# A change to a kernel

A Trainium2 kernel in raw Bass. Each change is traced through the code before it is run; then its result is given, and at the end why.

## The inputs

From the reference program:

~~~python
D_MODEL = 1024
BATCH = 1
SEQ = 256
DEPTH = 1
CHUNK = 64
N_META = 16
BLOCK = math.gcd(N_META, CHUNK)
N_MIXERS = 2
N_LAYERS_A = (DEPTH + N_MIXERS - 1) // N_MIXERS
N_LAYERS_B = DEPTH // N_MIXERS
EPS = 1e-6
D_FF = 2816
A_HEADS = 8
A_DK = D_MODEL // 2 // A_HEADS
A_DV = D_MODEL // A_HEADS
A_CONV = 4
A_QK = A_HEADS * A_DK
A_V = A_HEADS * A_DV
A_COLS = 2 * A_QK + 2 * A_V + 2 * A_HEADS
B_HEADS = 8
B_DK = 128
B_DV = D_MODEL // B_HEADS
B_F = B_HEADS * B_DK
B_I = B_HEADS * B_DV
B_COLS = 2 * B_F + 2 * B_I
DEPTH_2 = 2
N_A_LAYERS = DEPTH_2 // 2
N_B_LAYERS = DEPTH_2 - N_A_LAYERS
NEG_INF = -1e30
GDN_QK_HEADS = 8
GDN_V_HEADS = 16
GDN_HEAD_DIM = 128
GDN_QK_DIM = GDN_QK_HEADS * GDN_HEAD_DIM
GDN_V_DIM = GDN_V_HEADS * GDN_HEAD_DIM
GDN_CONV_DIM = 2 * GDN_QK_DIM + GDN_V_DIM
GDN_IN_DIM = GDN_CONV_DIM + GDN_V_DIM + 2 * GDN_V_HEADS
GDN_CONV_WIDTH = 4
GDN_CHUNK = 64
SWA_Q_HEADS = 16
SWA_KV_HEADS = 4
SWA_GROUP = SWA_Q_HEADS // SWA_KV_HEADS
SWA_WINDOW = 128
def setup_inputs(seed=0):
    out = dict(first_inputs(seed))
    for name, value in second_inputs(seed + 1).items():
        if name != "x":
            out[name + "_2"] = value
    return out
def setup_inputs(seed=0):
    import zlib
    import numpy as np
    out = dict(_drawn_inputs(seed))
    spreads = {}
    factors = {'a_conv_b': 3.451,
     'a_norm_w_2': 4.205,
     'a_out_norm_w_2': 6.774,
     'kv_norm_w_2': 8.0,
     'b_norm_w_2': 8.0,
     'b_sinks_2': 197.091,
     'ffn_norm_w_2': 4.184,
     'ffn_conv_b_2': 4.063,
     'final_norm_w_2': 22.533,
     'rel_bias_table_2': 3.201}
    for name, (base, spread) in spreads.items():
        noise = np.random.default_rng([zlib.crc32(name.encode()), seed]).standard_normal(out[name].shape)
        drawn = base * np.exp(spread * noise) if base else spread * noise
        out[name] = jnp.asarray(drawn.astype(out[name].dtype))
    for name, factor in factors.items():
        out[name] = (out[name] * factor).astype(out[name].dtype)
    return out
~~~

## The kernel

This version passes the check below. Parts that the changes do not touch are left out, as marked.

~~~python
from contextlib import ExitStack
import concourse.bass as bass
import numpy as np
from concourse import mybir
F32 = mybir.dt.float32
F32R = mybir.dt.float32r
ALU = mybir.AluOpType
ACT = mybir.ActivationFunctionType
AX = mybir.AxisListType
P = 128
D = 1024
DC = D // P
SEQ = 256
META = 16
TM = SEQ + META
# ... lines 16 to 21 left out
GDN_V = 16
# ... lines 23 to 27 left out
SLOTS = 4
# ... lines 29 to 56 left out
class Steps:
    def __init__(self, sem, names):
        self.sem, self.names, self.at = sem, list(names), 0
    def prime(self, eng):
        eng.sem_inc(self.sem, len(self.names))
    def done(self, instruction, name):
        assert self.names[self.at % len(self.names)] == name, (self.names[self.at % len(self.names)], name)
        self.at += 1
        instruction.then_inc(self.sem, 1)
    def past(self, name):
        return self.sem, len(self.names) + self.names.index(name) + 1
    def wait(self, eng, it, name, back=0):
        n = len(self.names)
        eng.wait_ge(self.sem, (it + (1 - back)) * n + self.names.index(name) + 1)
class Stage:
    def __init__(self, name, weights, iters, units, banks, T, rhs, off=0, look=None, wide=None):
        self.name, self.weights, self.iters, self.units = name, weights, iters, units
        self.banks, self.T, self.rhs, self.off = banks, T, rhs, off
        self.look = look if look is not None else len(banks)
        self.groups = 1 + max(g for u in units for g, _ in u)
        self.first_k = {g: min(k for u in units for q, k in u if q == g) for g in range(self.groups)}
        self.last_k = {g: max(k for u in units for q, k in u if q == g) for g in range(self.groups)}
        self.unit_of = {g: max(n for n, u in enumerate(units) if any(q == g for q, _ in u)) for g in range(self.groups)}
        self.at = [sum(len(u) for u in units[:n]) for n in range(len(units))]
        self.wide = wide
# ... lines 82 to 86 left out
def whole(groups, ks=DC):
# ... lines 88 to 91 left out
        at = 0
# ... lines 93 to 96 left out
def program(nc, a):
    with ExitStack() as ctx:
# ... lines 99 to 128 left out
        mean = sb("mean", [P, P])
        R = row("R")
        RC = row("RC", (P, 4))
        ACC = row("ACC")
        TP = [row(f"tp{i}", (P, 3 + TM)) for i in range(2)]
# ... lines 134 to 143 left out
        SQB, CV, SG, PR, SC = (buf[i:i + 2] for i in range(0, 10, 2))
        CONV = CV + SG
        spare = work + 10 * TM * 4 + 64
        spare_size = work + work_size - spare
        XH, XL = carve(xreg, xreg_size, XH=([P, DC, TM], F32R), XL=([P, DC, TM], F32R))
        gains = {n: vec[:, VEC[n]:VEC[n] + DC] for n in ("g0", "g1", "g2", "g3", "g4", "g5", "ga", "gkv", "gb", "gf0",
                                                        "gf1", "gfin")}
        def v(name, i):
            return vec[:, VEC[name] + i:VEC[name] + i + 1] if isinstance(i, int) else vec[:, bass.ds(VEC[name] + i, 1)]
        ident = cst[:, C_ID:C_ID + P]
        eps = scratch[:, 0:1]
        bank = [ctx.enter_context(nc.psum_tensor(f"bank{i}", [P, 512], F32)) for i in range(8)]
        AH, AL = carve(big, big_size, AH=([P, FC, TM], F32R), AL=([P, FC, TM], F32R))
        YG, SQ = carve(ext, ext_size, YG=([P, DC, TM], F32), SQ=([P, DC, TM], F32))
# ... lines 158 to 160 left out
        wd_d, x_d, xt_d = (nc.dram_tensor(n, (P, 1024), F32, kind="Internal").ap() for n in ("wd_d", "x_d", "xt_d"))
        bias_d = nc.dram_tensor("bias_d", (16, 16, 3 * P), F32, kind="Internal").ap()
        X, A = (XH, XL), (AH, AL)
# ... lines 164 to 171 left out
        up1 = stage("up1", a["w_up1"], 11, up_units, [0, 1, 2, 3], TM, X, wide=[4, 5, 6, 7])
        down1 = stage("down1", a["w_down1"], 4, down_units, [2, 3], TM, A)
# ... lines 174 to 177 left out
        MH, ML = carve(ext + 8704, ext_size - 8704, mMH=([P, DC, SEQ], F32R), mML=([P, DC, SEQ], F32R))
        mout0 = stage("mout0", a["w_mout"][0:1], 1, [[(g, 2 * u + k) for g in range(4) for k in (0, 1)] for u in range(SLOTS)],
                      [0, 0, 1, 1], SEQ, (MH, ML))
        mout1 = stage("mout1", a["w_mout"][1:2], 1, whole(4), [2, 3, 0, 1], SEQ, (MH, ML))
        up2 = stage("up2", a["w_up2"], 11, up_units, [0, 1, 2, 3], SEQ, X, wide=[4, 5, 6, 7])
        down2 = stage("down2", a["w_down2"], 4, down_units, [2, 3], SEQ, A)
# ... lines 184 to 190 left out
        YL, = carve(ext, ext_size, YL=([P, 16, SEQ], F32R))
        YH, = carve(ext + 32768, 16384, YH=([P, 16, SEQ], F32R))
# ... lines 193 to 196 left out
        gout1 = stage("gout1", a["w_gout"][2:4], 2, cut(2, (8, 8)), [2, 3], SEQ, (YH, YL))
# ... lines 198 to 200 left out
        BH, BL, BT, OH = carve(ext, ext_size, BH=([P, DC, SEQ], F32R), BL=([P, DC, SEQ], F32R),
# ... lines 202 to 207 left out
        so1 = stage("so1", a["w_so"][1:2], 1, whole(4), [6, 7, 2, 3], SEQ, (OH, OL))
        up4 = stage("up4", a["w_up4"], 11, up_units, [0, 1, 2, 3], SEQ, X)
        down4 = stage("down4", a["w_down4"], 4, down_units, [2, 3], SEQ, A)
        for st in stages:
# ... lines 212 to 222 left out
        s_h0 = [sem(f"s_h0_{i}") for i in range(1 + DC // 2)]
# ... lines 224 to 231 left out
        s_tmp = sem("s_tmp")
# ... lines 233 to 245 left out
        def warm(eng, func):
            eng.activation(scratch[:, 1:2], scratch[:, 0:1], func)
# ... lines 248 to 293 left out
        def split_lo(eng, st, it, u):
            s, n = u % SLOTS, len(st.units[u])
            eng.wait_ge(s_hi[s], turn(st, it, u) + 1)
            eng.tensor_tensor(WL[s][:, 0:n, :], raw[s][:, 0:n, :], WH[s][:, 0:n, :].bitcast(F32),
                              ALU.subtract).then_inc(s_lo[s], 1)
# ... lines 299 to 305 stand in the diff
                return c.order[kind]
# ... lines 307 to 321 stand in the diff
                            item[1](eng, 0, u - item[0])
            def body(it, last, first):
                for u in range(U):
# ... lines 325 to 344 stand in the diff
                            item[1](eng, it - 1, u - item[0] + U)
            start = 0
            if st.wide is not None:
                opening()
                start = 1
            elif st.iters > 1 and (hooks or max(lags) > 0):
# ... lines 351 to 360 left out
        def multiply_opening(eng, st, n):
            (hi, lo), T, G = st.rhs, st.T, st.groups
            for u in range(SLOTS):
# ... lines 364 to 367 left out
                for j in (0, 1):
# ... lines 369 to 378 left out
                    for g in range(G):
                        mm = eng.matmul(bank[st.wide[g]][:, 0:T], WH[u][:, 2 * g + j, :], xl, start=False,
                                        stop=k == DC - 1)
                mm.then_inc(s_pe[u], 1)
# ... lines 383 to 392 stand in the diff
                    eng.wait_ge(s_ev, group(st, it, g) + 5 - st.look)
                if g == 0 and rhs_wait:
# ... lines 395 to 400 left out
        def keep_warm(eng, n):
            for _ in range(n):
                eng.matmul(bank[7][:, 0:P], mean[:, :], ones[:, :], start=True, stop=True)
        def multiply(eng, st, hooks=None, rhs_wait=None):
            def body(it, first):
                for u in range(len(st.units)):
                    if first and hooks and u in hooks:
                        hooks[u](eng)
                    multiply_unit(eng, st, it, u, rhs_wait if first else None)
            if st.wide is not None:
# ... lines 411 to 421 stand in the diff
                    with eng.Fori(2, st.iters) as it:
                        body(it, False)
                return
            first = bool(hooks or rhs_wait)
            if first:
                body(0, True)
            if st.iters - first:
# ... lines 429 to 432 left out
        class Norm:
            pass
        def starts(T):
            return (0, P) if T == SEQ else (0, P, T - P)
        class Root(Norm):
            def __init__(self, b, T):
# ... lines 439 to 448 stand in the diff
            def inverse(self, eng):
                eng.wait_ge(s_rt, self.i)
                eng.reciprocal(RC[:, 0:len(self.at)], RC[:, 0:len(self.at)]).then_inc(s_rc, 1)
            def spread(self, eng):
                eng.wait_ge(s_rc, self.i)
                for i, t in enumerate(self.at):
                    mm = eng.transpose(self.b[:, t:t + P], RC[:, i:i + 1].to_broadcast([P, P]), ident)
                mm.then_inc(s_sp, 1)
            def spread_done(self, eng):
                eng.wait_ge(s_sp, self.i)
        def norm_before(gain, T, h_from):
# ... lines 460 to 465 left out
            def high(eng, c):
                o.h(eng, c)
                eng.activation(XH[:, c, 0:T], H[:, c, o.off:TM], ACT.Identity, bias=0.0,
                               scale=gains[gain][:, c:c + 1]).then_inc(s_xh, 1)
            def square(eng, c):
                o.h(eng, c)
                eng.activation(SQ[:, c, 0:T], H[:, c, o.off:TM], ACT.Square).then_inc(s_sq, 1)
            def act(eng):
                for c in range(DC):
                    high(eng, c)
                    square(eng, c)
# ... lines 477 to 481 left out
            def add(eng, c):
                if c == 0:
                    return
                eng.wait_ge(s_sq, o.sq + c + 1)
                if c > 1:
                    eng.wait_ge(s_ss, o.ss + c - 1)
                eng.tensor_tensor(ACC[:, 0:T], (SQ[:, 0, 0:T] if c == 1 else ACC[:, 0:T]), SQ[:, c, 0:T],
                                  ALU.add).then_inc(s_ss, 1)
            def pe(eng):
                eng.wait_ge(s_ss, o.ss + DC - 1)
                o.stat(eng)
            def copy(eng):
                o.spread_done(eng)
                eng.activation(R[:, 0:T], bank[3][:, 0:T], ACT.Copy).then_inc(s_r, 1)
# ... lines 496 to 502 stand in the diff
        def norm_streamed(st, which=0):
            o = Root(4, SEQ)
            o.r, n_r[0] = n_r[0], n_r[0] + 1
            T, G = SEQ, st.groups
# ... lines 507 to 512 stand in the diff
                eng.activation(R[:, 0:T], bank[4][:, 0:T], ACT.Copy).then_inc(s_r, 1)
            o.pe, o.rstd = pe, rstd
            o.rhs = lambda eng, i=which: lambda k: st.dv.wait(eng, k // G, f"low{i}_{k % G}")
            o.ready = lambda eng: eng.wait_ge(s_r, o.r + 1)
            return o
        def norm_after(st, T):
            o = Root(3, T)
            o.h0, n_h[0] = n_h[0], n_h[0] + DC
# ... lines 521 to 539 stand in the diff
            return o
        primed = []
# ... lines 542 to 547 left out
        class UpSteps:
# ... lines 549 to 558 left out
            def scale(self, eng, it, u):
# ... lines 560 to 563 left out
                dst = (CV if u % 2 == 0 else SC)[u // 2][:, 0:T]
# ... lines 565 to 570 left out
            def prod(self, eng, it, u):
# ... lines 572 to 577 left out
            def high(self, eng, it, u):
                b, T = u // 2, self.st.T
                if u % 2:
                    self.prods.wait(eng, it, f"prod{b}")
# ... lines 582 to 589 left out
            def rhs_wait(self, eng):
                def wait(k):
                    if k == 0:
                        self.lows.wait(eng, self.st.iters - 3, "low1")
                    elif k >= FC - 4:
                        self.lows.wait(eng, k // 2, f"low{k % 2}")
                return wait
        class ConvUpSteps(UpSteps):
# ... lines 598 to 610 left out
            def scale(self, eng, it, u):
# ... lines 612 to 614 left out
                self.taps.wait(eng, it, f"tap0_{(u - 2) % 4}", back=int(u < 2))
                group_done(eng, st, it, u)
                leave(st, it, u, eng.tensor_tensor(TP[u % 2][:, 3:3 + T], bank[st.banks[u]][:, 0:T], R[:, 0:T],
# ... lines 618 to 637 stand in the diff
                if u % 2 == 0:
                    self.taps.wait(eng, it, f"tap0_{u}")
                    self.silus.done(eng.activation(SG[b][:, 0:T], CV[b][:, 0:T], ACT.Silu), f"silu{b}")
            def prod(self, eng, it, u):
                b, T = u // 2, self.st.T
                if u % 2:
                    self.taps.wait(eng, it, f"tap0_{u}")
                    self.silus.wait(eng, it, f"silu{b}")
                    self.prods.done(eng.tensor_tensor(PR[b][:, 0:T], SG[b][:, 0:T], SC[b][:, 0:T], ALU.mult),
                                    f"prod{b}")
        class NormedSteps:
            def __init__(self, st, gain, factor, m0=0):
                self.st, self.gain, self.factor, self.m0 = st, gain, factor, m0
                G = st.groups
# ... lines 652 to 658 stand in the diff
                eng.wait_ge(s_ms, n_ms[0])
            def dve(self, eng, it, u):
                st, T = self.st, self.st.T
                for g in range(self.G):
                    if st.unit_of[g] == u:
                        m = it * self.G + g + self.m0
                        self.ac.wait(eng, it, f"sq{g | 1 if st is mout0 else g}")
# ... lines 666 to 671 stand in the diff
            def act(self, eng, it, u):
                st, T = self.st, self.st.T
                for g in range(self.G):
                    if st.unit_of[g] == u:
                        group_done(eng, st, it, g)
                        self.dv.wait(eng, it, f"acc{(g - 2) % self.G}", back=int(g < 2))
                        self.ac.done(eng.activation(SQB[g % 2][:, 0:T], psum(st, it, g), ACT.Square),
                                     f"sq{g}")
            def pool(self, eng, it, u):
                pass
        class AddSteps:
            def __init__(self, st, norms, m0=0):
                self.st, self.norms, self.m0 = st, norms, m0
                G = self.G = st.groups
                n = range(len(norms))
                self.dv = steps("dve", st.name, [x for g in range(G) for x in ([f"low{i}_{g}" for i in n]
# ... lines 688 to 706 stand in the diff
                st, h = self.st, self.place(it, g)
                group_done(eng, st, it, g)
                leave(st, it, g, eng.tensor_tensor(h, psum(st, it, g).unsqueeze(1), h, ALU.add))
            def rest(self, eng, it, g):
                m, T, h = it * self.G + g + self.m0, self.st.T, self.place(it, g)
                for i, (gain, hi, lo) in enumerate(self.norms):
                    self.ac.wait(eng, it, f"high{i}_{g}")
# ... lines 714 to 719 stand in the diff
            def act(self, eng, it, u):
                st, T = self.st, self.st.T
                for g in range(self.G):
                    if st.unit_of[g] != u:
                        continue
                    m = it * self.G + g + self.m0
                    h = H[:, bass.ds(m, 1), META:TM]
                    self.dv.wait(eng, it, f"acc{(g - 2) % self.G}", back=int(g < 2))
                    evacuated(eng, st, it, g)
                    for i, (gain, hi, lo) in enumerate(self.norms):
                        self.ac.done(eng.activation(hi[:, bass.ds(m, 1), 0:T], h, ACT.Identity, bias=0.0,
                                                    scale=v(gain, m)), f"high{i}_{g}")
                    self.ac.done(eng.activation(SQB[g % 2][:, 0:T].unsqueeze(1), h, ACT.Square), f"sq{g}")
            def pool(self, eng, it, u):
                pass
        class ConvSteps:
# ... lines 736 to 743 left out
            def scale(self, eng, it, u):
# ... lines 745 to 747 left out
                self.taps.wait(eng, it, f"tap0_{(u - 2) % 4}", back=int(u < 2))
# ... lines 749 to 751 left out
            def tap3(self, eng, it, u):
                m, T = it * 4 + u + self.m0, self.st.T
                evacuated(eng, self.st, it, u)
                self.silus.wait(eng, it, f"silu{u}", back=1)
                self.tap3s.done(eng.activation(CONV[u][:, 0:T], TP[u % 2][:, 3:3 + T], ACT.Identity,
                                               bias=v(self.bias, m) if self.bias else 0.0,
                                               scale=v(self.w, m + 3 * self.M)), f"tap3_{u}")
            def tap(self, eng, it, u):
                m, T, dst = it * 4 + u + self.m0, self.st.T, CONV[u][:, 0:self.st.T]
                self.tap3s.wait(eng, it, f"tap3_{u}")
                for t in (2, 1, 0):
                    self.taps.done(eng.scalar_tensor_tensor(dst, TP[u % 2][:, t:t + T], v(self.w, m + t * self.M), dst,
                                                            ALU.mult, ALU.add), f"tap{t}_{u}")
                    if t:
                        self.taps.wait(eng, it, f"tap{t}_{u}")
# ... lines 767 to 771 left out
        class ScaleSteps:
# ... lines 773 to 777 left out
            def scale(self, eng, it, u):
# ... lines 779 to 789 left out
        QK, VT, OG, NMB, ENB = carve(big, big_size, mQK=([P, 8, TM], F32), mVT=([P, 8, TM], F32),
# ... lines 791 to 796 left out
        class MGateSteps:
# ... lines 798 to 817 left out
            def dve_rest(self, eng):
                d, ac = self.dv, self.ac
                ac.wait(eng, 0, "ln")
# ... lines 821 to 831 left out
            def act(self, eng):
                d, ac = self.dv, self.ac
                d.wait(eng, 0, "bf")
                ac.done(eng.activation(G1[:, :], GF[:, :], ACT.Abs), "abs")
                ac.wait(eng, 0, "abs")
                ac.done(eng.activation(G2[:, :], G1[:, :], ACT.Exp, scale=-1.0), "exp")
                ac.wait(eng, 0, "exp")
                ac.done(eng.activation(G2[:, :], G2[:, :], ACT.Ln, bias=1.0), "ln")
            def act_rest(self, eng):
                self.dv.wait(eng, 0, "nm")
                self.ac.done(eng.activation(G1[:, :], G1[:, :], ACT.Exp, scale=-1.0), "enm")
            def pool(self, eng):
                self.dv.wait(eng, 0, "negM")
# ... lines 845 to 863 left out
        class MCore:
# ... lines 865 to 890 left out
            def evicted(self, eng, j):
                if j < 8:
                    eng.wait_ge(*self.V.past(f"tap{j}_0"))
# ... lines 894 to 905 left out
            def act(self, eng):
# ... lines 907 to 921 left out
                def qs(j):
                    x = QK[:, self.chunk(j), :]
                    eng.wait_ge(*V.past(f"tap{j}_0"))
# ... lines 925 to 1070 left out
            def dve(self, eng):
# ... lines 1072 to 1074 left out
                def lo(j):
                    split_lo(eng, *self.units[j])
# ... lines 1077 to 1084 left out
                def taps(j):
# ... lines 1086 to 1088 left out
                    for t in (2, 1, 0):
# ... lines 1090 to 1092 left out
                        if t:
                            eng.wait_ge(*V.past(f"tap{j}_{t}"))
# ... lines 1095 to 1243 left out
                def lo(j):
                    split_lo(eng, *self.units[j])
# ... lines 1246 to 1414 left out
            def dve(self, eng, it=0):
                st, d, n = self.st, self.dv, GDN_V
                d.done(eng.memset(dO[:, :], 1.0), "one")
                self.norm.ready(eng)
                group_done(eng, st, it, 0)
                b = bank[st.banks[0]]
                d.done(eng.tensor_tensor(dB[:, :], b[0:n, 0:SEQ], R[0:n, 0:SEQ], ALU.mult), "b")
                leave(st, it, 0, eng.tensor_tensor(dA[:, :], b[32:32 + n, 0:SEQ], R[32:32 + n, 0:SEQ], ALU.mult))
                evacuated(eng, st, it, 0)
                d.done(eng.tensor_scalar(dA[:, :], dA[:, :], vec[0:n, VEC["dn"] + 1:VEC["dn"] + 2], None, ALU.add), "x")
                d.wait(eng, it, "x")
                d.done(eng.tensor_scalar(dG[:, :], dA[:, :], 0.0, None, ALU.max), "pos")
# ... lines 1427 to 1440 left out
            def act(self, eng, it=0):
                d, ac = self.dv, self.ac
                ac.done(eng.activation(dE[:, 0:1], vec[0:GDN_V, VEC["dn"]:VEC["dn"] + 1], ACT.Exp), "ea")
                d.wait(eng, it, "b")
                ac.done(eng.activation(dB[:, :], dB[:, :], ACT.Exp, scale=-1.0), "eb")
                d.wait(eng, it, "x")
                ac.done(eng.activation(d1[:, :], dA[:, :], ACT.Abs), "abs")
                ac.wait(eng, it, "abs")
                ac.done(eng.activation(d2[:, :], d1[:, :], ACT.Exp, scale=-1.0), "exp")
                ac.wait(eng, it, "exp")
                ac.done(eng.activation(d2[:, :], d2[:, :], ACT.Ln, bias=1.0), "ln")
# ... lines 1452 to 1457 left out
            def pe(self, eng):
                self.dv.wait(eng, 0, "gc1")
                for c in (0, 1):
                    for q, src in enumerate((dA, dB)):
                        o = (2 * c + q) * GDN_V
                        eng.transpose(bank[3][:, o:o + GDN_V], src[:, c * P:(c + 1) * P],
                                      ident[0:GDN_V, 0:GDN_V]).then_inc(self.pe_done, 1)
# ... lines 1465 to 1470 left out
        B = 32
# ... lines 1472 to 1477 left out
        U, = carve(ext + 32768, 16384, gU=([P, GDN_V, 2, P], F32))
# ... lines 1479 to 1497 left out
        class GCore:
# ... lines 1499 to 1559 left out
            def lo(self, eng, j):
                split_lo(eng, *self.units[j])
# ... lines 1562 to 1852 left out
                def lo(j):
                    self.lo(eng, j)
# ... lines 1855 to 2161 left out
                def lo(j):
                    self.lo(eng, j)
# ... lines 2164 to 2257 left out
            def pe(self, eng):
# ... lines 2259 to 2292 left out
                def ss(g):
                    b = (2, 4)[g % 2]
                    eng.wait_ge(*A.past(f"sq{g}"))
# ... lines 2296 to 2301 left out
                    if g > 1:
                        eng.wait_ge(*V.past(f"at{g - 2}"))
# ... lines 2304 to 2535 left out
            def act(self, eng, it, u):
                pass
# ... lines 2538 to 2554 left out
        class SCore:
# ... lines 2556 to 2650 left out
                def lo(j):
                    split_lo(eng, *self.units[j])
# ... lines 2653 to 2756 left out
            def pool(self, eng):
                A, V, T, G = self.A, self.V, self.T, self.G
                def lo(j):
                    split_lo(eng, *self.units[j])
# ... lines 2761 to 2786 left out
                snk(10)
                snk(15)
# ... lines 2789 to 2795 stand in the diff
                    j, q = n // 4, n % 4
                    st, it, u = self.units[j]
# ... lines 2798 to 2810 left out
                    for i in (2 * q, 2 * q + 1):
                        g, k = st.units[u][i]
                        if j == 0:
                            down3.dv.wait(eng, k // 2, f"low1_{k % 2}")
                        xh, xl = hi[:, k, 0:SEQ], lo[:, k, 0:SEQ]
                        out = psum(so0, 0, g) if st is so0 else bank[j % 2][:, 0:SEQ]
                        first, last = k == st.first_k[g], k == st.last_k[g]
                        if st is so0:
                            first, last = first and g % 2 == 0, last and g % 2 == 1
# ... lines 2820 to 2922 left out
        def loaded(eng, c=None):
            eng.wait_ge(s_h0[DC // 2 if c == 0 else c // 2], 16)
        n1 = norm_before("g0", TM, loaded)
        up1.norm = n1
        c_up1 = UpSteps(up1, n1)
        c_down1 = NormedSteps(down1, "g1", 0.5)
        a1 = norm_after(down1, TM)
        n2 = norm_before("g2", TM, a1.chunk)
# ... lines 2931 to 2935 left out
        c_mout1 = NormedSteps(mout1, "g3", 1.0, 4)
        a3 = norm_after(mout1, SEQ)
        n4 = norm_before("g4", SEQ, a3.chunk)
        up2.norm = n4
        c_up2 = UpSteps(up2, n4)
        c_down2 = NormedSteps(down2, "g5", 0.5)
        a5 = norm_after(down2, SEQ)
        n6 = norm_before("ga", SEQ, a5.chunk)
# ... lines 2944 to 2947 left out
        c_gout0 = AddSteps(gout0, [("gf0", XH, XL)])
        c_gout1 = AddSteps(gout1, [("gf0", XH, XL)], 4)
        n7 = norm_streamed(gout1)
        def rhs7(eng):
            def wait(k):
                if k < 4:
                    c_gout0.dv.wait(eng, 0, f"low0_{k}")
                else:
                    c_gout1.dv.wait(eng, (k - 4) // 2, f"low0_{k % 2}")
# ... lines 2957 to 2962 left out
        c_so0 = AddSteps(so0, [("gf1", XH, XL)])
        c_so1 = AddSteps(so1, [("gf1", XH, XL)], 4)
        n9 = norm_streamed(so1)
        def rhs9(eng):
            def wait(k):
                if k < 4:
                    c_so0.dv.wait(eng, 0, f"low0_{k}")
                else:
                    c_so1.dv.wait(eng, 0, f"low0_{k - 4}")
# ... lines 2972 to 2974 left out
        n10 = norm_streamed(down4)
# ... lines 2976 to 2979 left out
        def walk_all(eng, kind):
            def go(st, c, **hooks):
# ... lines 2982 to 2998 stand in the diff
                eng.activation(WH[0][:, 0:TILES:2, :], raw[0][:, 0:TILES:2, :], ACT.Copy).then_inc(s_first_hi, 1)
                n1.high(eng, 1)
                eng.wait_ge(s_raw[0], 16)
                eng.activation(WH[0][:, 1:TILES:2, :], raw[0][:, 1:TILES:2, :], ACT.Copy).then_inc(s_hi[0], 1)
            if kind == "dve":
                n1.low(eng, 0)
# ... lines 3005 to 3011 left out
            for u in range(1, SLOTS):
                for c in (2 * u, 2 * u + 1):
                    if kind == "act":
                        n1.high(eng, c)
# ... lines 3016 to 3038 stand in the diff
            if kind == "dve":
                c_mout0.before(eng)
                c_mout0.dve(eng, 0, 3)
                c_mout0.dv.wait(eng, 0, "acc3")
            if kind == "act":
# ... lines 3044 to 3059 stand in the diff
                if kind == "act":
                    warm(eng, ACT.Sqrt)
                go(st, c)
# ... lines 3063 to 3071 left out
            if kind == "dve":
                for u in range(SLOTS):
                    split(eng, kind, ggate, 0, u)
                n6.inverse(eng)
                for u in range(SLOTS):
                    split(eng, kind, gz1, 0, u)
                for u in range(SLOTS):
                    c_gz0.scale(eng, 0, u)
# ... lines 3080 to 3107 stand in the diff
                for c in (DC - 2, DC - 1):
                    evacuated(eng, down4, down4.iters - 1, 1)
                    eng.activation(YG[:, c, 0:SEQ], H[:, c, META:TM], ACT.Identity, bias=0.0,
                                   scale=gains["gfin"][:, c:c + 1]).then_inc(s_tail, 1)
                n10.root(eng)
# ... lines 3113 to 3120 left out
            if kind == "pool":
                eng.wait_ge(s_r2, 1)
                for c in (DC - 2, DC - 1):
                    eng.wait_ge(s_tail, c + 3 - DC)
                    eng.tensor_tensor(YG[:, c, 0:SEQ], YG[:, c, 0:SEQ], R[:, 0:SEQ], ALU.mult).then_inc(s_fin2, 1)
        block = ctx.enter_context(nc.Block())
        @block.sync
        def _(eng):
            eng.dma_start(H[:, 0:1, :], a["h0"][:, 0:1, :]).then_inc(s_h0[DC // 2], 16)
            w0 = up1.weights[0].rearrange("p (g k) m -> p g k m", g=4)
            eng.dma_start(raw[0][:, 0:TILES:2, :], w0[:, :, 0, :]).then_inc(s_first, 16)
            eng.dma_start(H[:, 1:2, :], a["h0"][:, 1:2, :]).then_inc(s_h0[0], 16)
            eng.dma_start(raw[0][:, 1:TILES:2, :], w0[:, :, 1, :]).then_inc(s_raw[0], 16)
            for u in range(1, SLOTS):
                eng.dma_start(H[:, 2 * u:2 * u + 2, :], a["h0"][:, 2 * u:2 * u + 2, :]).then_inc(s_h0[u], 16)
# ... lines 3136 to 3141 left out
            eng.dma_start(a["out"][:, DC - 2:DC, :], YG[:, DC - 2:DC, 0:SEQ]).then_inc(s_out, 16)
            eng.wait_ge(s_out, 16 * DC // 2)
        @block.gpsimd
        def _(eng):
# ... lines 3146 to 3152 stand in the diff
            eng.wait_ge(s_in2, 16)
            walk_all(eng, "pool")
        @block.scalar
# ... lines 3156 to 3163 left out
        def _(eng):
# ... lines 3165 to 3170 left out
            eng.memset(mean[:, :], 1.0 / D).then_inc(s_ms, 1)
# ... lines 3172 to 3177 left out
        def _(eng):
            prime(eng, "pe")
            for s in range(SLOTS):
                eng.sem_inc(s_pe[s], 1)
# ... lines 3182 to 3209 stand in the diff
            for u in (1, 2, 3):
                multiply_unit(eng, ggate, 0, u, ahead=True)
            n6.spread(eng)
            multiply_unit(eng, gz1, 0, 0, ahead=True)
            multiply_unit(eng, gz1, 0, 1, ahead=True)
# ... lines 3215 to 3219 left out
            for it in (0, 1):
                for u in range(SLOTS):
                    multiply_unit(eng, gout1, it, u, ahead=it == 0)
            multiply(eng, up3, {1: n7.pe, 2: n7.spread}, rhs7(eng))
            multiply(eng, down3, None, c_up3.rhs_wait(eng))
            multiply(eng, skv, {1: n8.pe, 2: n8.spread}, n8.rhs(eng))
            core3.pe(eng)
            for u in range(SLOTS):
# ... lines 3228 to 3234 stand in the diff
            mm.then_inc(s_sp2, 1)
def _tiles(w):
    k, m = w.shape
    return w.reshape(k // P, P, m // P, P).transpose(2, 1, 0, 3)
def _bodies(tiles, groups):
# ... lines 3240 to 3311 left out
~~~

## The check

Each version is built for the chip and then run in the instruction-level simulator with its race detector on. The run must end, and the outputs must be finite and agree with the reference within bounds. A version can fail by a data race, a semaphore race, a deadlock, NaN or inf, wrong values, a read of memory that it has not written, or a refusal by the build. The simulator fills memory that was never written with NaN and refuses most reads of bytes that still belong to an earlier tile. The race detector takes semaphore waits and drains, with what follows from them, as order. Queue order serves between TensorE's matmuls and transposes, except in the row-tile case below; on another engine it does not order a compute instruction's write after an earlier compute instruction's read, whatever the distance. It also counts as data races, when nothing orders them, two engines on one PSUM bank and 32-partition quadrant, reads included; two matmuls from different row tiles of one tiling mode into one bank and quadrant; and two Pool instructions in which different Q7 cores both read or both write the same 16 partitions, the cores being counted from each operand's start partition. A wait on an engine's compute instruction covers its earlier compute instructions. Most reads of SBUF or PSUM bytes last written under another tensor's name are refused, padding included.

## Change 1, to the kernel above

~~~diff
--- before.py
+++ after.py
@@ -299,7 +299,7 @@
         def split(eng, kind, st, it, u):
             if kind == "act":
                 split_hi(eng, st, it, u)
-            elif (kind == "pool") == (u % SLOTS in st.pool_lo):
+            elif (kind == "pool") == (u % SLOTS in st.pool_lo and not (isinstance(it, int) and it == 0)):
                 split_lo(eng, st, it, u)
         def order(c, kind):
             if hasattr(c, "order"):
@@ -307,15 +307,16 @@
             if kind == "dve":
                 return [(0, c.dve), "split"]
             return ["split", (0, c.act if kind == "act" else c.pool)]
-        def walk(eng, kind, st, c, hooks):
+        def walk(eng, kind, st, c, hooks, late=0):
             U = len(st.units)
             todo = order(c, kind)
             lags = [item[0] for item in todo if item != "split"]
+            leaving = isinstance(c, (NormedSteps, AddSteps))
             def opening():
                 for u in range(U):
                     split(eng, kind, st, 1, u)
-                if kind in hooks:
-                    hooks[kind](eng)
+                    if "wide" in hooks:
+                        hooks["wide"].among(eng, kind, u)
                 for u in range(U):
                     for item in todo:
                         if item != "split" and u >= item[0]:
@@ -325,20 +326,16 @@
                     n = u + SLOTS
                     if first and kind in ("dve", "pool") and u in hooks:
                         hooks[u](eng)
-                    for item in todo:
+                    for item in (sorted(todo, key=lambda x: x == "split") if last and u == U - 1 and leaving else todo):
                         if item == "split":
-                            if last and u == U - 1 and kind == "act" and isinstance(c, NormedSteps):
-                                c.act(eng, it, u)
                             if n < U:
                                 split(eng, kind, st, it, n)
                             elif not last:
                                 split(eng, kind, st, it + 1, n - U)
-                            elif st.next is not None:
+                            elif st.next is not None and u < U - late:
                                 split(eng, kind, st.next, 0, n - U)
                             if first and kind == "act" and u in hooks:
                                 hooks[u](eng)
-                        elif last and u == U - 1 and kind == "act" and isinstance(c, NormedSteps):
-                            pass
                         elif u >= item[0]:
                             item[1](eng, it, u - item[0])
                         elif not first:
@@ -383,10 +380,12 @@
         def psum(st, it, g):
             c0 = g % 2 * SEQ if st in (gout0, mout0, so0) else 0
             return bank[st.bank_of(it, g)][:, c0:c0 + st.T]
-        def multiply_unit(eng, st, it, u, rhs_wait=None, ahead=False):
+        def multiply_unit(eng, st, it, u, rhs_wait=None, ahead=False, mid=None):
             (hi, lo), t0, T, s = st.rhs, st.off, st.T, u % SLOTS
             eng.wait_ge(s_lo[s], turn(st, it, u) + 2)
             for i, (g, k) in enumerate(st.units[u]):
+                if mid and 2 * i == len(st.units[u]):
+                    mid(eng)
                 out = bank[st.banks[g % len(st.banks)]][:, 0:T]
                 start, stop = k == st.first_k[g], k == st.last_k[g]
                 if start and not ahead:
@@ -411,11 +410,10 @@
                 n = st.norm
                 multiply_opening(eng, st, n)
                 multiply_unit(eng, st, 1, 0, ahead=True)
+                multiply_unit(eng, st, 1, 1, ahead=True)
                 n.pe(eng)
-                multiply_unit(eng, st, 1, 1, ahead=True)
                 eng.wait_ge(s_cst, 16)
-                n.spread(eng)
-                multiply_unit(eng, st, 1, 2, ahead=True)
+                multiply_unit(eng, st, 1, 2, ahead=True, mid=n.spread)
                 n.ready(eng)
                 multiply_unit(eng, st, 1, 3, ahead=True)
                 if st.iters > 2:
@@ -439,10 +437,20 @@
                 self.b, self.T, self.at = bank[b], T, starts(T)
                 self.i, n_st[0] = n_st[0] + 1, n_st[0] + 1
                 self.col = self.b[:, 500:500 + len(self.at)]
-            def stat(self, eng):
+            def stat(self, eng, rest=None, squares=None):
+                n = len(self.at)
                 for i, t in enumerate(self.at):
-                    mm = eng.matmul(self.col[:, i:i + 1], ACC[:, t:t + P], mean[:, 0:1], start=True, stop=True)
+                    mm = eng.matmul(self.col[:, i:i + 1], ACC[:, t:t + P], mean[:, 0:1], start=i == 0,
+                                    stop=not rest and i == n - 1)
+                if rest:
+                    rest(eng)
+                    for i, t in enumerate(self.at):
+                        mm = eng.matmul(self.col[:, i:i + 1], squares[:, t:t + P], mean[:, 0:1], start=False, stop=i == n - 1)
                 mm.then_inc(s_st, 1)
+            def stat_last(self, eng, st):
+                G, it = st.groups, st.iters - 1
+                st.dv.wait(eng, it, f"acc{G - 2}")
+                self.stat(eng, lambda eng: st.ac.wait(eng, it, f"sq{G - 1}"), SQB[(G - 1) % 2])
             def root(self, eng):
                 eng.wait_ge(s_st, self.i)
                 eng.activation(RC[:, 0:len(self.at)], self.col, ACT.Sqrt, bias=eps, scale=1.0).then_inc(s_rt, 1)
@@ -496,7 +504,20 @@
             def rstd(eng):
                 o.root(eng)
                 copy(eng)
-            o.copy = copy
+            def among(eng, kind, u):
+                if kind == "dve" and u < 2:
+                    for c in ((0, 1, 2, 3, 4), (5, 6, 7))[u]:
+                        add(eng, c)
+                if kind == "dve" and u == 2:
+                    o.inverse(eng)
+                if kind == "act" and u < 2 and o is n1:
+                    for c in range(4 * u, 4 * u + 4):
+                        square(eng, c)
+                if kind == "act" and u == 2:
+                    o.root(eng)
+                if kind == "act" and u == 3:
+                    copy(eng)
+            o.copy, o.among = copy, among
             o.high, o.square, o.act, o.low, o.add, o.pe, o.rstd = high, square, act, low, add, pe, rstd
             o.ready = lambda eng: eng.wait_ge(s_r, o.r + 1)
             return o
@@ -507,6 +528,7 @@
             def pe(eng):
                 st.dv.wait(eng, st.iters - 1, st.acc_last)
                 o.stat(eng)
+            o.pe_last = lambda eng: o.stat_last(eng, st)
             def rstd(eng):
                 o.root(eng)
                 o.spread_done(eng)
@@ -521,19 +543,20 @@
             o.t0, n_tmp[0] = n_tmp[0], n_tmp[0] + DC
             off = TM - T
             def pe(eng):
-                st.dv.wait(eng, st.iters - 1, st.acc_last)
-                o.stat(eng)
-            def dve(eng, follow):
+                o.stat_last(eng, st)
+            def dve(eng, follow, late, adds):
                 o.inverse(eng)
                 o.spread_done(eng)
                 for c in range(DC + 2):
+                    for u in late.get(c, ()):
+                        split(eng, "dve", st.next, 0, u)
                     if c < DC:
                         eng.tensor_tensor(YG[:, c, 0:T], YG[:, c, 0:T], bank[3][:, 0:T], ALU.mult).then_inc(s_tmp, 1)
                         eng.wait_ge(s_tmp, o.t0 + c + 1)
                         eng.tensor_tensor(H[:, c, off:TM], H[:, c, off:TM], YG[:, c, 0:T], ALU.add).then_inc(s_h, 1)
                     if 0 < c <= DC:
                         follow.low(eng, c - 1)
-                    if c > 1:
+                    if adds and c > 1:
                         follow.add(eng, c - 2)
             o.pe, o.dve = pe, dve
             o.chunk = lambda eng, c: eng.wait_ge(s_h, o.h0 + c + 1)
@@ -618,20 +641,24 @@
                                                    ALU.mult))
             def dst(self, u):
                 return (CV if u % 2 == 0 else SC)[u // 2][:, 0:self.st.T]
+            def sums(self, u):
+                return bank[6 + u % 2][:, 0:self.st.T]
             def tap2(self, eng, it, u):
                 m, T = it * 4 + u, self.st.T
                 evacuated(eng, self.st, it, u)
+                self.tap2s.done(eng.activation(self.sums(u), TP[u % 2][:, 3:3 + T], ACT.Identity,
+                                               bias=v(self.bias, m), scale=v(self.w, m + 88)), f"tap2_{u}")
+            def tap(self, eng, it, u):
+                m, T, acc = it * 4 + u, self.st.T, self.sums(u)
+                self.tap2s.wait(eng, it, f"tap2_{u}")
+                self.taps.done(eng.scalar_tensor_tensor(acc, TP[u % 2][:, 2:2 + T], v(self.w, m + 44), acc, ALU.mult,
+                                                        ALU.add), f"tap1_{u}")
+                self.taps.wait(eng, it, f"tap1_{u}")
                 if u % 2 == 0:
                     self.silus.wait(eng, it, f"silu{u // 2}", back=1)
-                self.tap2s.done(eng.activation(self.dst(u), TP[u % 2][:, 3:3 + T], ACT.Identity,
-                                               bias=v(self.bias, m), scale=v(self.w, m + 88)), f"tap2_{u}")
-            def tap(self, eng, it, u):
-                m, T, dst = it * 4 + u, self.st.T, self.dst(u)
-                self.tap2s.wait(eng, it, f"tap2_{u}")
-                self.taps.done(eng.scalar_tensor_tensor(dst, TP[u % 2][:, 2:2 + T], v(self.w, m + 44), dst, ALU.mult,
-                                                        ALU.add), f"tap1_{u}")
-                self.taps.wait(eng, it, f"tap1_{u}")
-                self.taps.done(eng.scalar_tensor_tensor(dst, TP[u % 2][:, 1:1 + T], v(self.w, m), dst, ALU.mult,
+                else:
+                    self.prods.wait(eng, it, f"prod{u // 2}", back=1)
+                self.taps.done(eng.scalar_tensor_tensor(self.dst(u), TP[u % 2][:, 1:1 + T], v(self.w, m), acc, ALU.mult,
                                                         ALU.add), f"tap0_{u}")
             def silu(self, eng, it, u):
                 b, T = u // 2, self.st.T
@@ -652,7 +679,7 @@
                 self.G = G
                 self.dv = steps("dve", st.name, [f"acc{g}" for g in range(G)])
                 self.ac = steps("act", st.name, [f"sq{g}" for g in range(G)])
-                st.dv, st.acc_last = self.dv, f"acc{G - 1}"
+                st.dv, st.ac, st.acc_last = self.dv, self.ac, f"acc{G - 1}"
             def before(self, eng):
                 eng.memset(ACC[:, :], 0.0).then_inc(s_ms, 1)
                 n_ms[0] += 1
@@ -666,6 +693,8 @@
                         leave(st, it, g, eng.tensor_scalar(YG[:, bass.ds(m, 1), 0:T],
                                                            psum(st, it, g).unsqueeze(1), v(self.gain, m),
                                                            self.factor, ALU.mult, ALU.mult))
+                        if st in (down1, mout1, down2) and isinstance(it, int) and m == DC - 1:
+                            return
                         self.dv.wait(eng, it, f"acc{(g - 1) % self.G}", back=int(g == 0))
                         self.dv.done(eng.tensor_tensor(ACC[:, 0:T], ACC[:, 0:T], SQB[g % 2][:, 0:T], ALU.add),
                                      f"acc{g}")
@@ -688,19 +717,21 @@
                                                                                + [f"acc{g}"])])
                 self.ac = steps("act", st.name, [x for g in range(G) for x in ([f"high{i}_{g}" for i in n]
                                                                                + [f"sq{g}"])])
-                st.dv, st.acc_last = self.dv, f"acc{G - 1}"
+                st.dv, st.ac, st.acc_last = self.dv, self.ac, f"acc{G - 1}"
+                self.order = {"dve": [(0, self.adds), "split", (0, self.rests)], "act": ["split", (0, self.act)],
+                              "pool": ["split", (0, self.pool)]}
             def before(self, eng):
                 eng.memset(ACC[:, :], 0.0).then_inc(s_ms, 1)
                 n_ms[0] += 1
                 eng.wait_ge(s_ms, n_ms[0])
-            def dve(self, eng, it, u):
-                groups = [g for g in range(self.G) if self.st.unit_of[g] == u]
-                for n, g in enumerate(groups):
-                    if n == 0:
+            def adds(self, eng, it, u):
+                for g in range(self.G):
+                    if self.st.unit_of[g] == u:
                         self.add(eng, it, g)
-                    if n + 1 < len(groups):
-                        self.add(eng, it, groups[n + 1])
-                    self.rest(eng, it, g)
+            def rests(self, eng, it, u):
+                for g in range(self.G):
+                    if self.st.unit_of[g] == u:
+                        self.rest(eng, it, g)
             def place(self, it, g):
                 return H[:, bass.ds(it * self.G + g + self.m0, 1), META:TM]
             def add(self, eng, it, g):
@@ -714,6 +745,8 @@
                     self.dv.done(eng.scalar_tensor_tensor(lo[:, bass.ds(m, 1), 0:T], h, v(gain, m),
                                                           hi[:, bass.ds(m, 1), 0:T].bitcast(F32), ALU.mult,
                                                           ALU.subtract), f"low{i}_{g}")
+                if self.st is down4 and isinstance(it, int) and m == DC - 1:
+                    return
                 self.ac.wait(eng, it, f"sq{g}")
                 self.dv.wait(eng, it, f"acc{(g - 1) % self.G}", back=int(g == 0))
                 self.dv.done(eng.tensor_tensor(ACC[:, 0:T], ACC[:, 0:T], SQB[g % 2][:, 0:T], ALU.add), f"acc{g}")
@@ -2789,7 +2822,6 @@
                 snk(14)
                 snk(12)
                 lo(11)
-                lo(15)
             def pe(self, eng):
                 A, V, T, G = self.A, self.V, self.T, self.G
                 def quarter(n):
@@ -2982,17 +3014,18 @@
                 walk(eng, kind, st, c, hooks.get(kind, {}))
             def core(c):
                 {"act": c.act, "dve": c.dve, "pool": c.pool}[kind](eng)
-            def normed(st, c, after, before):
-                if kind == "dve":
+            def normed(st, c, after, before, late=0, adds=False):
+                if kind == "dve" and st is not mout1:
                     c.before(eng)
-                if kind == "act":
+                if kind == "act" and st is not mout1:
                     warm(eng, ACT.Sqrt)
-                go(st, c)
+                walk(eng, kind, st, c, {}, {"act": 1, "dve": len(late)}.get(kind, 0))
                 if kind == "act":
                     after.root(eng)
+                    split(eng, kind, st.next, 0, SLOTS - 1)
                     before.act(eng)
                 if kind == "dve":
-                    after.dve(eng, before)
+                    after.dve(eng, before, late, adds)
             if kind == "act":
                 n1.high(eng, 0)
                 eng.wait_ge(s_first, 16)
@@ -3016,23 +3049,16 @@
                     if kind == "dve":
                         n1.low(eng, c)
                 split(eng, kind, stages[0], 0, u)
+            go(up1, c_up1, act={"wide": n1}, dve={"wide": n1})
             if kind in ("act", "dve"):
                 eng.wait_ge(s_in2, 16)
-            for c in range(DC):
-                if kind == "act":
-                    n1.square(eng, c)
-                if kind == "dve":
-                    n1.add(eng, c)
-            go(up1, c_up1, act={"act": n1.rstd}, dve={"dve": n1.inverse})
-            normed(down1, c_down1, a1, n2)
+            normed(down1, c_down1, a1, n2, {4: [3]})
             if kind == "pool":
                 pool_onehot(eng)
             for u in range(SLOTS):
                 split(eng, kind, mv, 1, u)
-            if kind == "act":
-                n2.rstd(eng)
+                n2.among(eng, kind, u)
             if kind == "dve":
-                n2.inverse(eng)
                 for u in range(SLOTS):
                     c_mv.scale(eng, 0, u)
             core(core1)
@@ -3044,16 +3070,11 @@
                 c_mout0.act(eng, 0, 3)
                 c_mout0.dv.wait(eng, 0, "acc3")
                 warm(eng, ACT.Sqrt)
-            go(mout1, c_mout1)
-            if kind == "act":
-                a3.root(eng)
-                n4.act(eng)
-            if kind == "dve":
-                a3.dve(eng, n4)
+            normed(mout1, c_mout1, a3, n4, {3: [2], 5: [3]})
             if kind == "dve":
                 eng.wait_ge(s_bias, 16)
-            go(up2, c_up2, act={"act": n4.rstd}, dve={"dve": n4.inverse})
-            normed(down2, c_down2, a5, n6)
+            go(up2, c_up2, act={"wide": n4}, dve={"wide": n4})
+            normed(down2, c_down2, a5, n6, {4: [3]}, True)
             def added(st, c):
                 if kind == "dve":
                     c.before(eng)
@@ -3080,28 +3101,30 @@
             core(core2)
             if kind == "dve":
                 c_gout0.before(eng)
-                c_gout0.dve(eng, 0, 6)
-                c_gout0.dve(eng, 0, 7)
+                c_gout0.adds(eng, 0, 6)
+                c_gout0.rests(eng, 0, 6)
+                c_gout0.adds(eng, 0, 7)
+                c_gout0.rests(eng, 0, 7)
                 c_gout0.dv.wait(eng, 0, "acc3")
             if kind == "act":
                 c_gout0.act(eng, 0, 6)
                 c_gout0.act(eng, 0, 7)
                 c_gout0.dv.wait(eng, 0, "acc3")
-                warm(eng, ACT.Sqrt)
-            go(gout1, c_gout1)
+            go(gout1, c_gout1, act={1: lambda eng: warm(eng, ACT.Sqrt)})
             go(up3, c_up3, act={0: n7.rstd}, dve={0: n7.inverse}, pool={u: c_kv.load_bias(u) for u in range(SLOTS)})
             added(down3, c_down3)
             go(skv, c_kv, act={0: n8.rstd}, dve={0: n8.inverse})
             core(core3)
             if kind == "dve":
                 c_so0.before(eng)
-                c_so0.dve(eng, 0, 3)
+                c_so0.adds(eng, 0, 3)
+                split_lo(eng, so1, 0, 3)
+                c_so0.rests(eng, 0, 3)
                 c_so0.dv.wait(eng, 0, "acc3")
             if kind == "act":
                 c_so0.act(eng, 0, 3)
                 c_so0.dv.wait(eng, 0, "acc3")
-                warm(eng, ACT.Sqrt)
-            go(so1, c_so1)
+            go(so1, c_so1, act={1: lambda eng: warm(eng, ACT.Sqrt)})
             go(up4, c_up4, act={0: n9.rstd}, dve={0: n9.inverse})
             added(down4, c_down4)
             if kind == "act":
@@ -3146,7 +3169,7 @@
             for s in LO_POOL:
                 eng.sem_inc(s_lo[s], 1)
             prime(eng, "pool")
-            eng.wait_ge(s_h0[DC // 2 - 1], 16)
+            eng.wait_ge(s_h0[1], 16)
             eng.dma_start(vec[:, VEC["acw"]:VECS], a["vecs"][:, VEC["acw"]:VECS]).then_inc(s_in2, 16)
             eng.dma_start(cst[:, :], a["consts"]).then_inc(s_cst, 16)
             eng.dma_start(rel[0:BUCKETS, :], a["rel_table"]).then_inc(s_rel, 16)
@@ -3182,28 +3205,28 @@
             eng.wait_ge(s_ms, MEMSETS)
             multiply(eng, up1)
             multiply(eng, down1, None, c_up1.rhs_wait(eng))
-            keep_warm(eng, 5)
+            keep_warm(eng, 1)
             a1.pe(eng)
-            keep_warm(eng, 1)
+            keep_warm(eng, 2)
             a1.spread(eng)
-            keep_warm(eng, 3)
+            keep_warm(eng, 4)
             multiply(eng, mv)
             multiply(eng, mgate)
             core1.pe(eng)
             for u in range(SLOTS):
                 multiply_unit(eng, mout1, 0, u, ahead=u < 2)
-            keep_warm(eng, 5)
+            keep_warm(eng, 1)
             a3.pe(eng)
-            keep_warm(eng, 1)
+            keep_warm(eng, 2)
             a3.spread(eng)
-            keep_warm(eng, 3)
+            keep_warm(eng, 4)
             multiply(eng, up2)
             multiply(eng, down2, None, c_up2.rhs_wait(eng))
-            keep_warm(eng, 5)
+            keep_warm(eng, 1)
             a5.pe(eng)
-            keep_warm(eng, 1)
+            keep_warm(eng, 2)
             a5.spread(eng)
-            keep_warm(eng, 3)
+            keep_warm(eng, 4)
             multiply_opening(eng, gz0, n6)
             multiply_unit(eng, ggate, 0, 0, ahead=True)
             n6.pe(eng)
@@ -3228,7 +3251,7 @@
                 multiply_unit(eng, so1, 0, u, ahead=True)
             multiply(eng, up4, {1: n9.pe, 2: n9.spread}, rhs9(eng))
             multiply(eng, down4, None, c_up4.rhs_wait(eng))
-            n10.pe(eng)
+            n10.pe_last(eng)
             n10.spread(eng)
             for i, t in enumerate((0, P)):
                 mm = eng.transpose(bank[6][:, t:t + P], RC[:, i:i + 1].to_broadcast([P, P]), ident)
~~~

### Trace

1. Hunks in order.
   - `split`: lo splits with int `it == 0` go from Pool to DVE (s_lo, WL).
   - `walk`: the "wide" hook runs inside `opening`, the last unit is reordered, and `late` skips splits for `st.next`.
   - `multiply_unit` gains `mid`; the wide opening on PE is reordered.
   - `Root.stat`: one start flag, optional second accumulation from SQB. New `stat_last`.
   - `among` spreads squares, adds, root, inverse and copy.
   - `norm_after`: `pe` becomes `stat_last`; `dve` takes `late` and `adds`.
   - ConvUpSteps: the tap sum moves to banks 6 and 7.
   - NormedSteps and AddSteps: the last acc is skipped; AddSteps is split into `adds` and `rests`.
   - Core 3: `lo(15)` moves from Pool to DVE.
   - `walk_all`: new calls, warm as a hook, s_in2 wait after up1.
   - Pool waits s_h0[1]; keep_warm counts change; `n10.pe_last`.

2. Split ownership. Could both engines, or neither, do a lo? `st.next` is always split with literal 0, so Pool declines and DVE takes it. In the opening `it` is 1, so the old division holds. In up3 and up4 the `Fori` index is not an int on either engine. For slot 3 of up1, PE's wait is turn 0 + 2 = 2 and needs both Pool's prime and DVE's first increment. Later increments chain through `eng.wait_ge(s_hi[s], turn(st, it, u) + 1)`. The split_hi lines are left out. Nothing printed breaks.

3. Late splits. mout1 with {3:[2], 5:[3]}: the DVE walk does next units 0 and 1 (`u < U - 2`), and 2 and 3 follow inside `after.dve`. ACT skips only unit 3 and does it right after `after.root(eng)`, before `before.act`. DVE at c = 5 needs s_hi[3], which does not depend on H chunk 5. No cycle.

4. Wide opening. PE: units (1,0) and (1,1), stat, then (1,2) with spread at i = 4 of 8 tiles. DVE: split 0, adds 0-4, split 1, adds 5-7, split 2, inverse, split 3. ACT: root after split 2, copy after split 3. PE unit (1,2) needs DVE's or Pool's split 2, which precedes inverse; spread needs inverse, which needs root, which needs stat. Everything can proceed. Unit u works on group u (`bank[st.banks[u]]`), so bank 3 stays free until `n.ready`.

5. ConvUp sums. ACT writes bank 6+u%2, then DVE reads and writes it. Can ACT's `tap2(u+2)` meet DVE's `tap(u)` on one bank? `tap2` waits `evacuated` for u+2, and that scale waited for `tap0_{(u - 2) % 4}`, here tap0_u. Ordered. Operands: TP in SBUF, acc in PSUM, fp32: one PSUM input, legal for VectorE. The overwrite of CV is closed by the silu wait with back=1, that of SC by the prod wait with back=1.

6. `stat` flags. With `start=i == 0`, the first matmul clears the bits of the whole bank over all four quadrants. Columns 501 and 502 then overwrite, and the SQB pass accumulates on set bits. This agrees with the Trainium skill's PSUM page: `first_mm` clears the 2 KiB bank over the written quadrants. Values are right: ACC through group G-2 plus the last square.

7. Skipped acc. down1: G = 2, last it = 3, m = 3*2+1 = 7, so `acc1` is not issued. It also used to cover the write of YG[:, 7]. Is DVE's later read of YG[:, 7] still ordered? DVE waits s_sp; PE raised it after waiting s_rc; s_rc comes from the reciprocal, behind the YG write on DVE. A wait on an engine's compute instruction covers its earlier compute instructions, so this read is closed.

8. The same removed wait also guarded PSUM. Which bank holds down1's group 1? `down1 = stage("down1", ..., [2, 3], TM, A)` and `out = bank[st.banks[g % len(st.banks)]]`, so group 1 is in bank 3. Where does a1's stat write? `o = Root(3, T)` gives `self.col = bank[3][:, 500:503]`. Same bank, all 128 partitions on both sides.

9. Order before the change: PE waited `st.acc_last` = acc1 of it 3. acc1 is behind DVE's `leave(...)` tensor_scalar reading bank 3 and behind sq1, ACT's read of bank 3. Both reads were finished when stat wrote.

10. Order now: `st.dv.wait(eng, it, f"acc{G - 2}")` = acc0 of it 3, then the ACC matmuls into bank 3 go out at once; only afterwards does `rest` wait for sq1. What does acc0 cover? DVE waited sq0 for it, wrote YG[:, 6] from bank 2, and added SQB[0]. ACT's `activation(SQB[1], psum(st, it, 1), ACT.Square)` comes after sq0 and is not covered. DVE's tensor_scalar on psum(…, 1) comes after acc0 and is not covered either.

11. Does something else order them? `keep_warm(eng, 1)` has no wait. The s_ev wait in `multiply_unit` is taken only at a group's start, and the last iteration has no later group. The sq1 wait covers ACT's read only for the second set of matmuls. DVE's bank 3 read itself starts after `self.ac.wait(... sq1)`, so the second set is unordered with it too. `bank_of` is left out, but it must name the bank that the matmul writes, and that line is printed.

12. Columns 0:272 and 500:503 are disjoint, so no value is lost through bytes. The Trainium skill's PSUM page makes the hazard one of bank × quadrant, disjoint columns included, for TensorE write against a ScalarE or VectorE read.

13. Other uses. down2 with a5: same banks [2, 3], same Root(3), same fault. mout1: banks [2,3,0,1], group 3 in bank 1, and acc2 covers group 1's read of bank 3, so it is clean. n10 uses Root(4) with down4 on [2, 3]: clean. Fewer keep_warm matmuls only narrow the gap.

14. Core 3: DVE's `split_lo(eng, so1, 0, 3)` follows the so0 adds, which depend only on so0 matmuls issued ahead of so1. The hi(15) line is left out. `adds` then `rests` keeps the low/acc name order. No fault shows.

15. Weighing: the unordered bank 3 accesses at the end of down1 come first and hold on any schedule, since no semaphore path joins them. Everything before them in up1 closes. The forecast is a report of a PSUM bank conflict between a1's stat matmul and ACT's Square or DVE's scaling of group 1.

Verdict before the run: it fails with a data race (chance of passing: 5 in 100).

### Result

The version failed with a data race.

~~~text
PsumBankConflict: PSUM bank conflict (core 0): Activation READ(bank3) and the earlier PE WRITE(bank3) both use PSUM bank 3, partitions 0-31, and nothing orders them: the earlier instruction is PE instruction #1594 and engine Activation is only synchronized with PE instructions through #1590.
Prior Instruction I-7330 :  PE Matmult out=[dt.float32@bank3_set+502:[[512, 128], [1, 1]]] in=[dt.float32@mean_65_set:[[128, 128], [1, 1]], dt.float32@ACC_68_set+144:[[272, 128], [1, 128]]] start_tensor_calc=False stop_tensor_calc=False tile_size=(128, 128) tile_position=(0, 0) 
Current Instruction I-1670 : ACT Activation wait:S[dve_down1]>=8 out=[dt.float32@sqb1_76_set:[[272, 128], [1, 272]]] in=[dt.float32@bank3_set:[[512, 128], [1, 272]], 0, 1, 0] func=ActivationFunctionType.Square  update:S[act_down1]++1
~~~

## Trying a fix

Steps 8 to 10 found this fault. PE #1594 is a1's ACC matmul on bank 3, column 502; `acc0` of iteration 3 (count 9) releases it. The Activation READ is the Square of down1's group 1, which waits for dve_down1>=8, `acc1` of iteration 2. The repair moves norm_after's column to bank 2, whose group 0 reads `acc0` or `acc2` covers.

~~~diff
--- before.py
+++ after.py
@@ -540,4 +540,5 @@
         def norm_after(st, T):
             o = Root(3, T)
+            o.col = bank[2][:, 500:500 + len(o.at)]
             o.h0, n_h[0] = n_h[0], n_h[0] + DC
             o.t0, n_tmp[0] = n_tmp[0], n_tmp[0] + DC
~~~

Both readers of bank 2 precede the awaited acc in a1, a3 and a5. Spread still writes bank 3 but waits s_rc, behind the DVE scaling and sq1, and behind root's read of bank 2. PE's keep_warm stays in bank 7, and later bank 2 matmuls follow spread. Columns 500 to 502 lie beyond the group's output. The remaining risk is a second fault in later stages or left-out lines, since the run stopped at down1. Chance of passing: 80 in 100.

The patched version passed the check.

The pass confirms that with the column in bank 2 the checker finds a1, a3 and a5 ordered; the patched version was not run on a chip. The patch cures the fault, adds no wait, and keeps the early ACC matmuls and the late sq1 wait. It mends a5 through the same line and also moves a3, which step 13 found clean. No run tested a5's move alone.

## Why change 1 failed

The rule comes from the message and the Trainium skill's PSUM page: two engines must not use one bank and quadrant at once, even at disjoint columns. In the passing kernel, `st.dv.wait(eng, st.iters - 1, st.acc_last)` waited for acc1, behind both reads.

That page measured PE writes against ScalarE and VectorE reads on trn2 raising `PSUM_COLLISION`, mostly with wrong data read, so a chip is exposed to harm.

The trace in hindsight. The forecast was right, by the right cause. Steps 8 to 11 decided it and hold. Step 4's "Unit u works on group u" rests on the left-out `up_units`; steps 2 and 14 also lean on left-out split lines. Step 13 named a second place, down2 with a5. The patched version does not have it, since `norm_after` serves both. The patched version's pass also settles, for the checker, the split ownership, the late splits, the sums in banks 6 and 7 and the two-part statistic.

To carry over. When a PE wait is moved to an earlier step so that a statistic can start sooner, list every PSUM access of another engine that the old wait covered, and check that the new wait, or another path, still orders each one in the bank and quadrant that the early matmul writes, whatever the columns.
